# A change to a kernel

A Trainium2 kernel in raw Bass. Each change is traced through the code before it is run; then its result is given, and at the end why.

## The inputs

From the reference program:

~~~python
D_MODEL = 1024
BATCH = 1
SEQ = 1024
DEPTH = 1
DEC_BATCH = 8
DEC_SEQ = 8
PAST_LEN = 1024
PAGE_SIZE = 128
HEAD_DIM = 64
NSA_HEADS = 8
NSA_KV_HEADS = 2
NSA_GROUP = NSA_HEADS // NSA_KV_HEADS
CMP_BLOCK = 32
CMP_STRIDE = 16
CMP_HIDDEN = 2 * HEAD_DIM
SEL_BLOCK = 64
N_SELECT = 16
WINDOW = 512
FOX_HEADS = 8
N_BUCKETS = 32
MAX_DISTANCE = 128
D_FF = 2816
CONV_W = 3
PLE_DIM = 256
Q_BLOCK = 128
ALPHA = (2.0 * DEPTH) ** 0.25
BETA = (8.0 * DEPTH) ** -0.25
LN_EPS = 1e-5
NSA_Q_W = NSA_HEADS * HEAD_DIM
NSA_KV_W = NSA_KV_HEADS * HEAD_DIM
NSA_GATE_W = NSA_HEADS * 3
FOX_W = FOX_HEADS * HEAD_DIM
IN_SPLITS = (NSA_Q_W, 6 * NSA_KV_W, NSA_GATE_W, FOX_W, FOX_W, FOX_W, FOX_HEADS, D_MODEL, D_MODEL)
D_IN = sum(IN_SPLITS)
kernel_name = "hybrid_nsa_fox_decoder_step"
~~~

The reference program's inputs, by name, type and shape:

~~~text
x_prompt: float32 [1, 1024, 1024]
x_sample: float32 [8, 8, 1024]
p_prompt: float32 [1, 1, 1024, 256]
p_sample: float32 [1, 8, 8, 256]
cache_fox_kv: float32 [1, 80, 128, 2, 8, 64]
cache_fox_logf: float32 [1, 80, 128, 8]
cache_nsa_kv: float32 [1, 80, 128, 4, 2, 64]
state_nsa_win: float32 [1, 8, 512, 2, 2, 64]
state_ffn_conv: float32 [1, 8, 2, 2816]
page_table: int32 [8, 8]
w_in: float32 [1, 1024, 4896]
b_forget: float32 [1, 8]
nsa_cmp_pe: float32 [1, 2, 32, 64]
nsa_cmp_w1: float32 [1, 2, 32, 64, 128]
nsa_cmp_w2: float32 [1, 2, 128, 64]
rel_bias: float32 [32, 8]
w_branch_a: float32 [1, 512, 1024]
w_branch_b: float32 [1, 512, 1024]
w_out: float32 [1, 1024, 1024]
ln1_g: float32 [1, 1024]
ln1_b: float32 [1, 1024]
ln2_g: float32 [1, 1024]
ln2_b: float32 [1, 1024]
w_ffn_up: float32 [1, 1024, 2816]
w_ffn_gate: float32 [1, 1024, 2816]
ffn_conv_w: float32 [1, 3, 2816]
ffn_conv_b: float32 [1, 2816]
w_ffn_down: float32 [1, 2816, 1024]
w_ple: float32 [1, 256, 1024]
w_ple_gate: float32 [1, 1024, 1024]
~~~

## The kernel

This version passes the check below. Parts that the changes do not touch are left out, as marked.

~~~python
from contextlib import ExitStack
import concourse.bass as bass
from concourse import mybir
F32 = mybir.dt.float32
I32 = mybir.dt.int32
ALU = mybir.AluOpType
ACT = mybir.ActivationFunctionType
P = 128
D = 1024
KD = D // P
T = 1024
NREQ, TQ = 8, 8
# ... lines 13 to 18 left out
NTP = T // P
# ... lines 20 to 38 left out
NDIST = 1160
# ... lines 40 to 42 left out
CMP, SLC, WIN, FOX = 0, 1, 2, 3
def split(w, n=512):
    return [(s, min(n, w - s)) for s in range(0, w, n)]
# ... lines 46 to 48 left out
        self.ps = ctx.enter_context(nc.psum_tensor("ps", [P, 8, 512], F32))
        self.bank = self.ps[:].rearrange("p b n -> p (b n)")
# ... lines 51 to 58 left out
        return self.nc.dram_tensor(name, shape, F32, kind="Internal").ap()
# ... lines 60 to 103 left out
        for half in range(2):
# ... lines 105 to 114 left out
    nc, ps, bank = k.nc, k.ps, k.bank
    at = keep.early
# ... lines 117 to 270 left out
def bias_tile(io, h, masked, first, rows, width):
    row = io["bias_rows"][h if isinstance(h, int) else bass.ds(h, 1)]
    return bass.AP(row.tensor, row.offset + (NDIST if masked else 0) + DIST0 + first, [[2 * NDIST - 1, rows], [1, width]])
# ... lines 274 to 296 left out
def prepare_prompt(k, keep, io, rows):
    nc, ps, bank = k.nc, k.ps, k.bank
    rows_sync, rows_tensor, rows_scalar, rows_vector, rows_gpsimd = rows
    LOW, HIGH = 0, 7
    with ExitStack() as local:
# ... lines 302 to 319 left out
        pieces = split(2 * NDIST, 464)
# ... lines 321 to 364 left out
        def _(pe):
# ... lines 366 to 386 left out
            for n, (s, w_) in enumerate(pieces):
# ... lines 388 to 414 left out
        def _(act):
# ... lines 416 to 425 left out
            for n, (s, w_) in enumerate(pieces):
                act.wait_ge(table_ready, n + 1)
                nc.scalar.copy(rev[:, s:s + w_], ps[0:8, (LOW, HIGH)[n % 2], 0:w_]).then_inc(rev_done, 1)
            act.wait_ge(rev_done, len(pieces))
# ... lines 430 to 441 left out
            act.wait_ge(pb_saved, 1)
            for kv in range(2):
                nc.scalar.activation(cw.hid[:, kv].rearrange("p h n -> p (h n)"),
                                     ps[:, HIGH, kv * 2 * CMP_N:(kv + 1) * 2 * CMP_N], ACT.Gelu_apprx_tanh,
                                     bias=keep.cmp_bias[:, kv:kv + 1]).then_inc(hid_saved, 1)
            save(3)
        @block.vector
        def _(dve):
            rows_vector(dve)
            n = [0]
            def step(ins):
                n[0] += 1
                ins.then_inc(dve_step, 1)
                dve.wait_ge(dve_step, n[0])
            def save(g):
                dve.wait_ge(fox_ready, g + 1)
                nc.vector.tensor_scalar(keep.qfT[:, g, 0:726].rearrange("p (b n) -> p b n", b=2), ps[:, 1:3, 0:363], SCALE, None, ALU.mult)
                nc.vector.tensor_scalar(keep.qfT[:, g, 726:R], ps[:, 3, 0:R - 726], SCALE, None, ALU.mult).then_inc(fox_saved, 1)
            def turn_raw(c):
                for q in range(4):
                    for z_ in range(4):
                        rows = raw[z_ * 32:(z_ + 1) * 32, :, c].rearrange("p r t d -> p r (t d)")[:, :, q * 32:(q + 1) * 32]
                        ins = nc.vector.transpose(cw.rawT[q * 32:(q + 1) * 32, c].rearrange("p f (r z m) -> p r z m f", r=4, z=4)[:, :, z_],
                                                  rows.rearrange("p r (m f) -> p r m f", f=8))
                ins.then_inc(raw_turned, 1)
            def turn_logf():
                for q in range(2):
                    for z_ in range(4):
                        ins = nc.vector.transpose(
                            past[q * 32:(q + 1) * 32, 0:PAST].rearrange("p (c t) -> p c t", c=NPAGE)[:, :, z_ * 32:(z_ + 1) * 32],
                            logf_pages[z_ * 32:(z_ + 1) * 32, :, q * 32:(q + 1) * 32])
                ins.then_inc(past_a, 1)
            dve.wait_ge(bias_in, 48)
            dve.wait_ge(keep.pool_copied, 4 * NT)
            nc.vector.tensor_tensor(z[:], keep.ff[:], bf[:].rearrange("p (o h) -> p o h", o=1).broadcast_to([P, NT, 8]),
                                    ALU.add).then_inc(z_done, 1)
            dve.wait_ge(z_done, 1)
            nc.vector.tensor_scalar(neg_abs[:], z[:], -1.0, None, ALU.mult).then_inc(z_done, 1)
            dve.wait_ge(z_done, 2)
            nc.vector.tensor_tensor(neg_abs[:], neg_abs[:], z[:], ALU.min).then_inc(z_done, 1)
            dve.wait_ge(act_done, 2)
            step(nc.vector.tensor_scalar(w[:], e[:], 1.0, None, ALU.add))
            step(nc.vector.tensor_scalar(w[:], w[:], 1.0, TINY, ALU.subtract, ALU.max))
            step(nc.vector.reciprocal(w[:], w[:]))
            step(nc.vector.tensor_tensor(w[:], w[:], e[:], ALU.mult))
            step(nc.vector.tensor_tensor(w[:], w[:], ln[:], ALU.mult))
            step(nc.vector.tensor_scalar(z[:], z[:], 0.0, None, ALU.min))
            nc.vector.tensor_tensor(logf[:], z[:], w[:], ALU.subtract).then_inc(logf_done, 1)
            save(0)
            dve.wait_ge(logfT_done, 2)
            dve.wait_ge(table_set, 2)
            nc.vector.tensor_tensor_scan(neg_c[:], one[0:8].broadcast_to([8, T]), logfT[:, 0:T], 0.0, ALU.mult,
                                         ALU.subtract).then_inc(sums_done, 1)
            dve.wait_ge(cw_in, 16 * COMPRESSOR_DMAS)
            for l in range(16):
                for kv in range(2):
                    acc, row, weight = at.pe_sums[:, kv, :], cw.w1[:, kv, l, :], cw.pe[:, kv, l:l + 1]
                    if l == 0:
                        step(nc.vector.tensor_scalar(acc, row, weight, None, ALU.mult))
                    elif (l, kv) != (15, 1):
                        step(nc.vector.scalar_tensor_tensor(out=acc, in0=row, scalar=weight, in1=acc, op0=ALU.mult, op1=ALU.add))
                    else:
                        nc.vector.scalar_tensor_tensor(out=acc, in0=row, scalar=weight, in1=acc, op0=ALU.mult,
                                                       op1=ALU.add).then_inc(pe_weighted, 1)
            dve.wait_ge(raw_in, 16 * 8)
            for c in range(4):
                turn_raw(c)
            save(1)
            dve.wait_ge(pb_ready, 1)
            nc.vector.tensor_copy(keep.cmp_bias[:], ps[:, LOW, 0:2]).then_inc(pb_saved, 1)
            dve.wait_ge(keep.pages_in, 16 * NREQ * NPAGE)
            turn_logf()
            save(2)
            dve.wait_ge(past_a, 1)
            dve.wait_ge(new_in, 16 * NREQ)
            nc.vector.tensor_tensor_scan(past[:, 0:PAST + TQ], one[0:NREQ * 8].broadcast_to([NREQ * 8, PAST + TQ]), past[:, 0:PAST + TQ], 0.0,
                                         ALU.mult, ALU.subtract).then_inc(past_set, 1)
            dve.wait_ge(past_set, 1)
            nc.vector.tensor_copy(past[:, PAST + TQ:].rearrange("p (b t) -> p b t", t=TQ),
                                  past[:, PAST:PAST + TQ].rearrange("p (o t) -> p o t", o=1).broadcast_to([NREQ * 8, NREQ - 1, TQ])).then_inc(past_set, 1)
            dve.wait_ge(kcvc_ready, 1)
            nc.vector.tensor_copy(keep.kcT[:, 0:CMP_N], ps[:, HIGH, 0:CMP_N]).then_inc(kcvc_saved, 1)
            nc.vector.tensor_copy(keep.vc[0:CMP_N, :], ps[0:CMP_N, HIGH, HD:HD + P]).then_inc(kcvc_saved, 1)
class Pair:
    def __init__(self, n, turn, i, branch, j):
        self.n, self.turn, self.i, self.branch, self.j = n, turn, i, branch, j
        self.g = 2 * turn + j
        done = self.done = turn * NTP + TILE_ORDER.index(i)
        self.group = 4 * done + GROUPS.index(branch)
        if branch == CMP:
            self.k0, self.width = 0, 8 * i + 7
            self.slot, self.buf, self.freed = j, done % 2, self.group - 8 + 1
        else:
            big = BIG.index(branch)
            self.k0, self.width = 0, (i + 1) * P
            if branch == WIN:
                self.k0 = max(0, i - WINDOW // P) * P
                self.width = (i + 1) * P - self.k0
            self.slot = (6 * done + 2 * big + j) % 3
            self.buf = (3 * done + big) % 2
# ... lines 542 to 548 stand in the diff
ORDER = ((CMP, 0), (SLC, 0), (SLC, 1), (WIN, 0), (CMP, 1), (WIN, 1), (FOX, 0), (FOX, 1))
GROUPS, BIG = (SLC, CMP, WIN, FOX), (SLC, WIN, FOX)
PAIRS = [Pair((t * NTP + y) * 8 + x, t, i, br, j)
         for t in range(2) for y, i in enumerate(TILE_ORDER) for x, (br, j) in enumerate(ORDER)]
# ... lines 553 to 558 stand in the diff
def pair_no(turn, i, branch, j):
    return (turn * NTP + TILE_ORDER.index(i)) * 8 + ORDER.index((branch, j))
def prompt_attention(k, keep, io):
    nc, ps, bank = k.nc, k.ps, k.bank
    with ExitStack() as local:
        at = keep.early
        bias_slc, bias_win, bias_fox, diag_fox, causal = at.bias_slc, at.bias_win, at.bias_fox, at.diag_fox, at.causal
        probs, probs_cmp, nmax, sums = at.probs, at.probs_cmp, at.nmax, at.sums
        spare = keep.xT[:].rearrange("p c n -> p (c n)")
        probsT = spare[:, 0:8 * T].rearrange("p (b t h j q) -> p b t h j q", b=2, t=NTP, h=2, j=2)
        probsT_cmp = spare[:, 8 * T:9 * T].rearrange("p (b t h j q) -> p b t h j q", b=2, t=1, h=2, j=2)
        (mask_in, win_in, fox_in, scores_ready, half_max, logits_done, exp_done, guarded, inverse_ready,
         diag_ready, normed, turned_a, turned_b, saved_a, saved_b, pv_done, nsa_saved, fox_saved) = k.sems(
            "mask_in", "win_bias_in", "fox_bias_in", "scores_ready", "half_max", "logits_done",
            "exp_done", "sum_guarded", "inverse_ready", "diag_ready", "normed", "pa_turned_a", "pa_turned_b",
            "pa_saved_a", "pa_saved_b", "pv_done", "pa_nsa_saved", "pa_fox_saved")
        slc_in = keep.slc_in
        queries_ready, queries_a, queries_b = k.sems("fox3_ready", "fox3_saved_a", "fox3_saved_b")
        query_banks = TURN_BANKS
        keep.cw_in, = k.sems("cw_in_r")
        keep.k_in = k.sems(*(f"k_pages{s}_in" for s in range(4)))
        ahead = RequestLayout(keep, keep.arena)
        win_copied, zero_set = k.sems("win_copied", "zero_set")
# ... lines 582 to 588 stand in the diff
        def turned_of(p):
            return (probsT_cmp if p.branch == CMP else probsT)[:, p.buf]
        block = local.enter_context(nc.Block())
        @block.sync
        def _(sp):
            sp.dma_start(causal[:], io["c_causal"]).then_inc(mask_in, 16)
            for turn in range(2):
                if turn:
                    sp.wait_ge(logits_done, 2 * pair_no(0, LAST_TILE, CMP, 1) + 2)
                    slc_bias(sp, at, io, turn, slc_in)
                if turn:
                    sp.wait_ge(logits_done, 2 * pair_no(0, LAST_TILE, WIN, 1) + 2)
                for half in range(2):
                    for j in range(2):
                        sp.dma_start(bias_win[:, half, j, :],
                                     bias_tile(io, half * NG + 2 * turn + j, True, -WINDOW, P, WINDOW + P)).then_inc(win_in, 16)
                if turn:
                    sp.wait_ge(logits_done, 2 * pair_no(0, LAST_TILE, FOX, 1) + 2)
                for half in range(2):
                    for j in range(2):
                        row = io["neg_sums"][4 * turn + 2 * j + half:4 * turn + 2 * j + half + 1, :]
                        sp.dma_start(bias_fox[:, half, j, :], bass.AP(row.tensor, row.offset, [[0, P], [1, T]])).then_inc(fox_in, 16)
                if turn == 0:
                    sp.dma_start(io["o_win_sample"][:, 0:WINDOW - TQ, :],
                                 io["state_nsa_win"][0].rearrange("b t k h d -> b t (k h d)")[:, TQ:WINDOW, :]).then_inc(win_copied, 16)
                    sp.dma_start(io["o_win_sample"][:, WINDOW - TQ:WINDOW, :],
                                 io["o_win_rows"][T:R, :].rearrange("(b t) c -> b t c", t=TQ)).then_inc(win_copied, 16)
            for r in range(2):
                for h in range(8):
                    sp.dma_start(keep.gates_r[r * 64 + h * 8:r * 64 + h * 8 + 8, :, :],
                                 bass.AP(io["gate_rows"].tensor, r * TQ * 24 + h * 3,
                                         [[24, TQ], [24 * 2 * TQ, NREQ // 2], [1, 3]])).then_inc(win_copied, 16)
            keep.first_ids = {(0, r, p): sp.value_load(keep.page_ids[0:1, r * NPAGE + p:r * NPAGE + p + 1], min_val=0,
                                                       max_val=io["cache_fox_kv"].shape[1] - 1)
                              for r in range(2) for p in range(NPAGE)}
            rows = io["neg_rows"].rearrange("(b t) n -> b t n", t=TQ)
            for t in range(TQ):
                sp.dma_start(rows[:, t, :], io["neg_past"]).then_inc(win_copied, 16)
            sp.wait_ge(zero_set, 3)
            sp.dma_start(ahead.overlap[0:CMP_N, :], io["c_overlap"]).then_inc(keep.const_in, 16)
            for r in range(2):
                half = slice(r * 64, (r + 1) * 64)
                sp.dma_start(ahead.same[half, half], io["c_same"]).then_inc(keep.const_in, 16)
                sp.dma_start(ahead.block_no[half, :], io["c_block"]).then_inc(keep.const_in, 16)
                sp.dma_start(ahead.fox_new[half, 56 + 8 * r:64 + 8 * r], io["c_newmask"]).then_inc(keep.filled_in, 16)
            sp.wait_ge(win_copied, 16 * 26)
            sp.dma_start(ahead.neg_c, io["neg_rows"][0:P, :]).then_inc(keep.neg_c_in, 16)
            sp.wait_ge(logits_done, 2 * pair_no(1, LAST_TILE, CMP, 1) + 2)
            compressor_weights(sp, ahead, io, keep.cw_in)
            sp.wait_ge(logits_done, 2 * pair_no(1, LAST_TILE, WIN, 1) + 2)
            for p in range(4):
                key_pages(sp, ahead, io, keep.first_ids, 0, p, keep.k_in)
            sp.wait_ge(logits_done, 2 * NPAIR)
            for p in range(NPAGE):
                raw_page(sp, ahead, io, keep.first_ids, 0, 0, p, keep.raw_in)
# ... lines 644 to 654 stand in the diff
                        q = (keep.qfT if p.branch == FOX else keep.qT)[rows, p.g, p.i * P:(p.i + 1) * P]
                        if p.branch == FOX:
                            keys = keep.fkT[rows, p.g, cols]
                        elif p.branch == CMP:
                            keys = keep.kcT[rows, cols]
                        else:
                            keys = keep.keyT[rows, 0 if p.branch == SLC else 1, cols]
                        mm = pe.matmul(scores_at(p, half, s, w), q, keys, start=True, stop=True)
                        if s + w == p.width:
                            mm.then_inc(scores_ready, 1)
            def turn(p, c):
                t0, m = p.chunks[c]
                for half, turned, saved in ((0, turned_a, saved_b), (1, turned_b, saved_a)):
                    if c == 0:
                        pe.wait_ge(normed, 2 * p.n + half + 1)
                    if TURNED_BEFORE[p.n] + c + half >= 2:
                        pe.wait_ge(saved, TURNED_BEFORE[p.n] + c + half - 1)
                    for x, (kt, s, w) in enumerate(p.tiles[t0:t0 + m]):
                        mm = pe.transpose(ps[0:w, turn_bank(p, c, half), x * P:(x + 1) * P], probs_of(p, half, s, w), keep.ident[:])
                    mm.then_inc(turned, 1)
            def weighted_values(p, part):
                last = len(p.tiles) - 1
                cut = (last + 2) // 2
                some = list(enumerate(p.tiles))[part * cut:(part + 1) * cut]
                if p.branch != FOX and not some:
                    return
                pe.wait_ge(saved_a, TURNED_BEFORE[p.n + 1])
                pe.wait_ge(saved_b, TURNED_BEFORE[p.n + 1])
                turned = turned_of(p)
                done = p.done
                if p.branch == FOX:
                    if part == 0:
                        pe.wait_ge(nsa_saved, done + 1)
                    for j in (part,):
                        for x, (kt, s, w) in enumerate(p.tiles):
                            for half in range(2):
                                h = 2 * (2 * p.turn + j) + half
                                mm = pe.matmul(ps[half * HD:(half + 1) * HD, 6, 256 + j * P:256 + (j + 1) * P],
                                               keep.fv[:, kt, h * HD:(h + 1) * HD], turned[:, x, half, j, :],
                                               start=(x == 0), stop=(x == last))
                else:
                    if p.branch == SLC and part == 0 and done:
                        pe.wait_ge(fox_saved, done)
                    for x, (kt, s, w) in some:
                        for half in range(2):
                            v = keep.vc[0:w, :] if p.branch == CMP else (keep.v_slc if p.branch == SLC else keep.v_win)[:, kt, :]
                            mm = pe.matmul(ps[half * HD:(half + 1) * HD, 6, 0:256], v[:, half * HD:(half + 1) * HD],
                                           turned[0:w, x, half].rearrange("p j q -> p (j q)"),
                                           start=(p.branch == SLC and x == 0), stop=(p.branch == WIN and x == last))
                if part == 1 if p.branch == FOX else some[-1][0] == last:
                    mm.then_inc(pv_done, 1)
            def values_beside(n):
                for part in (1, 0):
                    q = n - 1 - part
                    if 0 <= q < NPAIR and PAIRS[q].j == 1:
                        weighted_values(PAIRS[q], part)
            def last_queries(b):
                t0, n = BLOCKS[b]
                for c in range(KD):
                    mm = pe.matmul(ps[:, query_banks[b], 0:n], query_place(keep, FOX, NG - 1)[:, c, :], keep.xT[:, c, t0:t0 + n],
                                   start=(c == 0), stop=(c == KD - 1))
                mm.then_inc(queries_ready, 1)
            pe.wait_ge(keep.wf_in[NG - 1], 16)
            scores(PAIRS[0])
            scores(PAIRS[1])
            last_queries(0)
            scores(PAIRS[2])
            last_queries(1)
            last_queries(2)
            pe.wait_ge(queries_a, 1)
            pe.wait_ge(queries_b, 1)
            for p in PAIRS:
                if p.n == 1:
                    pe.wait_ge(queries_a, 2)
                turn(p, 0)
                if p.n + AHEAD < NPAIR:
                    scores(PAIRS[p.n + AHEAD])
                values_beside(p.n)
                if len(p.chunks) > 1:
                    turn(p, 1)
# ... lines 735 to 737 left out
        def _(dve):
            def logits(p):
                if p.i == FIRST_TILE:
                    if p.branch in (SLC, CMP):
                        dve.wait_ge(slc_in[p.j], 32 * p.turn + 32)
                    elif p.j == 0:
                        dve.wait_ge(win_in if p.branch == WIN else fox_in, 64 * p.turn + 64)
                if p.j == 0 and p.branch == FOX:
                    dve.wait_ge(diag_ready, p.done + 1)
                for half in range(2):
# ... lines 748 to 750 left out
                    if p.branch == FOX:
                        first = p.width - P
# ... lines 753 to 757 left out
                        nc.vector.tensor_tensor_reduce(dst[:, first:], scores_at(p, half, first, P), diag_fox[:, p.done % 2, 2 * half + p.j, :],
                                                       -1.0, part if first else FLOOR, ALU.add, ALU.min, low).then_inc(logits_done, 1)
                        continue
                    if p.branch == SLC:
                        bias = bias_slc[:, half, p.j, T - p.width:T]
                    elif p.branch == WIN:
                        bias = bias_win[:, half, p.j, WINDOW + P - p.width:WINDOW + P]
                    else:
                        first = T - P + 31 - p.i * P
                        bias = bias_slc[:, half, p.j, first:first + 16 * (p.width - 1) + 1:16]
                    nc.vector.tensor_tensor_reduce(dst, scores_at(p, half), bias, -1.0, FLOOR, ALU.add, ALU.min,
                                                   low).then_inc(logits_done, 1)
# ... lines 770 to 787 left out
            for p in PAIRS[0:AHEAD]:
                logits(p)
            invert(PAIRS[0])
            invert(PAIRS[1])
            save_queries(0)
            save_queries(2)
            for p in PAIRS:
                save(p, 0)
                if p.n + AHEAD < NPAIR:
                    logits(PAIRS[p.n + AHEAD])
                if len(p.chunks) > 1:
                    save(p, 1)
                if p.n + AHEAD - 1 < NPAIR:
                    invert(PAIRS[p.n + AHEAD - 1])
        @block.scalar
        def _(act):
            def exps(p, half):
                act.wait_ge(logits_done, 2 * p.n + half + 1)
# ... lines 806 to 816 left out
            def save_out(p):
                heads, cols = slice(2 * p.turn, 2 * p.turn + 2), slice(p.i * P, (p.i + 1) * P)
                act.wait_ge(pv_done, p.group + 1)
                if p.branch == WIN:
                    nc.scalar.copy(keep.qT[:, heads, cols], ps[:, 6, 0:256].rearrange("p (j q) -> p j q", j=2)).then_inc(nsa_saved, 1)
                elif p.branch == FOX:
                    nc.scalar.copy(keep.qfT[:, heads, cols], ps[:, 6, 256:512].rearrange("p (j q) -> p j q", j=2)).then_inc(fox_saved, 1)
            for p in PAIRS[0:AHEAD]:
# ... lines 825 to 830 left out
            for p in PAIRS:
                save(p, 0)
                if p.n + AHEAD - 1 < NPAIR:
                    exps(PAIRS[p.n + AHEAD - 1], 1)
                if len(p.chunks) > 1:
                    save(p, 1)
                if p.n + AHEAD < NPAIR:
                    exps(PAIRS[p.n + AHEAD], 0)
                q = PAIRS[p.n - VALUES_BEHIND] if p.n >= VALUES_BEHIND else None
                if q and q.j == 1 and q.branch in (WIN, FOX):
                    save_out(q)
            save_out(PAIRS[-1])
        @block.gpsimd
        def _(pool):
            def set_diagonal(p):
                if p.i == FIRST_TILE:
                    pool.wait_ge(fox_in, 64 * p.turn + 64)
                if p.done % NTP >= 2:
                    pool.wait_ge(logits_done, 2 * pair_no(p.turn, TILE_ORDER[p.done % NTP - 2], FOX, 1) + 2)
# ... lines 850 to 859 left out
            for p in PAIRS:
                if p.branch == WIN and p.j == 0:
                    set_diagonal(p)
                pool.wait_ge(inverse_ready, p.n + 1)
                for half in range(2):
                    x = probs_of(p, half)
                    gate = 1.0 if p.branch == FOX else keep.gates[:, p.i, half * 12 + p.g * 3 + p.branch:half * 12 + p.g * 3 + p.branch + 1]
# ... lines 867 to 979 left out
        self.engine = [e for _, _, e in self.order]
# ... lines 981 to 1001 left out
        at = cut(arena)
# ... lines 1003 to 1025 left out
        at = cut(xT)
# ... lines 1027 to 1061 left out
def request_attention(k, keep, io, arena, x_back, m_there):
    nc, ps, bank = k.nc, k.ps, k.bank
# ... lines 1064 to 1067 left out
    at, ahead = RequestLayout(keep, arena), Layout(keep, arena)
    cache_pages = io["cache_fox_kv"].shape[1]
    raw_in, neg_c_in, const_in, queries_ready, neg_c_ready = keep.raw_in, keep.neg_c_in, keep.const_in, keep.queries_ready, keep.neg_c_ready
    over = [s for s in k.live if s not in (keep.cw_in, *keep.k_in, raw_in, neg_c_in, const_in, queries_ready, neg_c_ready)]
# ... lines 1072 to 1086 left out
    with nc.Block() as block:
# ... lines 1088 to 1154 left out
        def _(pool):
# ... lines 1156 to 1168 left out
            k.retire(over)
# ... lines 1170 to 1656 left out
def trunk(k, keep, io, arena, x_back, m_there):
    nc, ps, bank = k.nc, k.ps, k.bank
    x = keep.xT
    with ExitStack() as local:
        def sb(name, shape):
            return local.enter_context(nc.sbuf_tensor(name, shape, F32))
        at = Layout(keep, arena)
# ... lines 1664 to 2001 left out
        def _(dve):
# ... lines 2003 to 2051 left out
            def convolve(c2, j):
# ... lines 2053 to 2061 left out
                base = 12 * c2 + 2 * j
# ... lines 2063 to 2065 left out
                dve.wait_ge(conv_step, base + 1)
# ... lines 2067 to 2069 left out
                dve.wait_ge(conv_step, base + 2)
# ... lines 2071 to 2226 left out
        at = keep.early = EarlyLayout(arena)
# ... lines 2228 to 2247 left out
        row = np.where(masked, 32, bucket(dist))
# ... lines 2249 to 2252 left out
    row = np.arange(64)
# ... lines 2254 to 2281 left out
    for name, shape in _OUTS:
# ... lines 2283 to 2295 left out
~~~

## The check

Each version is built for the chip and then run in the instruction-level simulator with its race detector on. The run must end, and the outputs must be finite and agree with the reference within bounds. A version can fail by a data race, a semaphore race, a deadlock, NaN or inf, wrong values, a read of memory that it has not written, or a refusal by the build. The simulator fills memory that was never written with NaN and refuses most reads of bytes that still belong to an earlier tile. The race detector takes semaphore waits and drains, with what follows from them, as order. Queue order serves between TensorE's matmuls and transposes, except in the row-tile case below; on another engine it does not order a compute instruction's write after an earlier compute instruction's read, whatever the distance. It also counts as data races, when nothing orders them, two engines on one PSUM bank and 32-partition quadrant, reads included; two matmuls from different row tiles of one tiling mode into one bank and quadrant; and two Pool instructions in which different Q7 cores both read or both write the same 16 partitions, the cores being counted from each operand's start partition. A wait on an engine's compute instruction covers its earlier compute instructions. Most reads of SBUF or PSUM bytes last written under another tensor's name are refused, padding included.

## Change 1, to the kernel above

~~~diff
--- before.py
+++ after.py
@@ -542,7 +542,7 @@
             before = GROUPS.index(BIG[big - 2]) + 4 * (done - (big < 2))
             self.freed = before + 1
         self.tiles = [(self.k0 // P + t, s, w) for t, (s, w) in enumerate(split(self.width, P))]
-        self.wide = self.width > 512
+        self.banks = (0, 1) if self.width > 512 else ((n + 1) % 2,)
         self.chunks = split(len(self.tiles), 4)
 TILE_ORDER = (6, 0, 5, 1, 4, 2, 3, 7)
 FIRST_TILE, LAST_TILE = TILE_ORDER[0], TILE_ORDER[-1]
@@ -553,6 +553,8 @@
 NPAIR, AHEAD, VALUES_BEHIND = len(PAIRS), 3, 2
 TURNED_BEFORE = [sum(len(q.chunks) for q in PAIRS[:n]) for n in range(NPAIR + 1)]
 FOX_SPLITS = [sum(q.branch == FOX and q.i > 0 for q in PAIRS[:n]) for n in range(NPAIR + 1)]
+def bank_free(p, b):
+    return max((q.n + 1 for q in PAIRS[:p.n] if b in q.banks), default=0)
 TURN_BANKS = (4, 5, 7)
 def turn_bank(p, c, half):
     return TURN_BANKS[(2 * (TURNED_BEFORE[p.n] + c) + half) % 3]
@@ -582,7 +584,7 @@
         (keep.raw_in, keep.neg_c_in, keep.const_in, keep.filled_in, keep.queries_ready, keep.neg_c_ready) = k.sems(
             "raw_in_r", "neg_c_in", "const_in_r", "filled_in", "queries_ready", "neg_c_ready")
         def scores_at(p, half, s=0, w=None):
-            base = half * 1024 + (0 if p.wide else (p.n % 2) * 512)
+            base = half * 1024 + p.banks[0] * 512
             return bank[:, base + s:base + s + (p.width if w is None else w)]
         def probs_of(p, half, s=0, w=None):
             return (probs_cmp if p.branch == CMP else probs)[:, p.slot, half, s:s + (p.width if w is None else w)]
@@ -644,11 +646,9 @@
         @block.tensor
         def _(pe):
             def scores(p):
-                wait_for = p.n if p.wide or (p.n and PAIRS[p.n - 1].wide) else p.n - 1
-                if wait_for > 0:
-                    pe.wait_ge(logits_done, 2 * wait_for)
-                pieces = split(p.width)
-                for s, w in pieces:
+                for b, (s, w) in zip(p.banks, split(p.width)):
+                    if bank_free(p, b):
+                        pe.wait_ge(logits_done, 2 * bank_free(p, b))
                     cols = slice(p.k0 + s, p.k0 + s + w)
                     for half in range(2):
                         rows = slice(half * HD, (half + 1) * HD)
~~~

### Trace

1. The diff, hunk by hunk.
- Hunk 1: `self.wide` becomes `self.banks`: `(0, 1)` for width above 512, otherwise `((n + 1) % 2,)`.
- Hunk 2: new `bank_free(p, b)`: one more than the number of the last earlier pair that has `b` in its `banks`, or 0.
- Hunk 3: `scores_at` takes `base = half * 1024 + p.banks[0] * 512`. Touches PSUM banks 0 to 3 through `bank`.
- Hunk 4: `scores` drops the single wait on `logits_done` and waits once per piece, for `2 * bank_free(p, b)`.

2. Addresses. A bank holds 512 fp32 columns. Half 0 uses banks 0 and 1, half 1 uses banks 2 and 3. So `b = 0` means banks 0 and 2, `b = 1` means banks 1 and 3. For a wide pair `banks[0] = 0`, base is `half * 1024` as before; piece `s = 0` lands in b 0 and piece `s = 512` in b 1, matching the `zip`. The widest pair is 1024 columns, which gives 2 pieces, so `zip` drops none. A narrow pair has 1 piece and 1 bank. Writer and reader both go through `scores_at`, so they agree on the address. Each matmul stays inside one bank.

3. Widths. `TILE_ORDER` starts with i = 6. Pair 0 is CMP, width 8·6+7 = 55, banks (1,). Pairs 1 and 2 are SLC, width 896, wide. Pair 3 is WIN: k0 = (6−4)·128 = 256, width 896−256 = 640, wide. Pair 4 is CMP, banks ((4+1)%2,) = (1,). Pairs 5, 6, 7 are wide (640, 896, 896). Tile i = 0 gives pairs 8 to 15, all narrow (7 or 128): banks 1, 0, 1, 0, 1, 0, 1, 0. Tile i = 5 begins with pair 16, CMP, bank 1, then pair 17, width 768.

4. Semaphore meaning. `logits(p)` ends each half with `.then_inc(logits_done, 1)`, and `exps` waits for `2 * p.n + half + 1`. So `logits_done >= 2 * (q.n + 1)` means both halves of pair q have been read by VectorE. For FOX the increment sits on the diagonal instruction; the lines before it (753 to 757) are left out. The check counts a wait on an engine's compute instruction as covering its earlier compute instructions.

5. Waits, run by hand.
- Pair 0: bank_free = 0, no wait. Writes banks 1 and 3.
- Pair 1, piece 0: no earlier pair uses b 0, no wait. Writes banks 0 and 2. Piece 1: pair 0 uses b 1, wait 2.
- Pair 2: both pieces wait 4. Pair 3: both 6.
- Pair 4: b 1, last user pair 3, wait 8.
- Pair 5: piece 0, last user of b 0 is pair 3, wait 8; piece 1, last user pair 4, wait 10.
- Pair 8: b 1, wait 16. Pair 9: b 0, last user pair 7, wait 16. Pair 10: b 1, pair 8, wait 18.
- Pair 17: piece 0, pair 15, wait 32; piece 1, pair 16, wait 34.
- Pair 127 (FOX, i = 7, width 1024): both pieces wait 254.
Is any bank overwritten before its previous reader is done? Each piece waits for the logits of the last pair with that b, both halves. Earlier users were read earlier on VectorE and are covered by the same wait. The write after read is closed by `pe.wait_ge(logits_done, 2 * bank_free(p, b))`.

6. Two engines on one bank. While TensorE writes piece 0 of pair 5 into banks 0 and 2, VectorE may read pair 4, 55 columns in banks 1 and 3: different banks. When VectorE starts half 0 of a wide pair (banks 0, 1), `scores_ready` has come from the last piece for half 0, under `if s + w == p.width`, and TensorE may still write bank 3 only. The increments still come two per pair, half 0 then half 1. The wait on `scores_ready` in lines 748 to 750 is left out. The next pair's writes into banks 0 to 3 wait for the full count of step 5.

7. Row tiles. `rows = slice(half * HD, ...)` puts half 0 on partitions 0 to 63 and half 1 on 64 to 127, so these are two row tiles. The Trainium skill, page "PSUM — Partial Sum Buffer", states that different row tiles may not write one bank at once. Half 0 only ever writes banks 0 and 1, half 1 only banks 2 and 3, so no bank sees both tiles, whatever the parity.

8. Deadlock. The old wait was `2 * p.n` or `2 * (p.n - 1)`. The new value is at most `2 * p.n`. For a narrow pair after a narrow pair, the two have opposite parity, so the last user of b is at most pair n−2: wait at most `2 * (n - 1)`, as before. For a narrow pair after a wide one it is `2 * n`, as before. For a wide pair the wait before piece 1 is for an earlier pair's logits, which need only that pair's `scores_ready`, already issued. No wait is stronger than the old one and none depends on a later TensorE instruction, so no cycle is added.

9. Waits that went away. Old pair 1 waited for 2 before any matmul; now its piece 0 runs at once. Did that wait also order its inputs or banks 0 and 2? The inputs `keep.qT` and `keep.keyT` come from earlier blocks, as do those of pair 0, which never had a wait on `logits_done`. Banks: pair 0 first wrote banks 0 and 2; now banks 1 and 3 (pair 0) and 0 and 2 (pair 1) are all written with no wait on `logits_done`. In `prepare_prompt`, `save(g)` reads `ps[:, 1:3, ...]` and `ps[:, 3, ...]` on VectorE, and ScalarE's last act is `save(3)`, whose body is left out. The old code's unwaited write hit bank 2, inside that same range 1 to 3, and bank 0 (`LOW`). `prompt_attention` opens its own `nc.Block()`, and VectorE's last reads of bank 7 in the earlier block meet `last_queries` with no printed wait between them, so the order across the boundary comes from outside the printed lines. What a block boundary orders is not printed, and the Trainium skill does not say.

10. FOX queries. Which pair reads `keep.qfT[..., g = 3]`, saved in part by `save_queries`? Pairs with turn 1, j 1, from n = 71 on. TensorE has passed `pe.wait_ge(queries_a, 2)` at p.n == 1 and `queries_b` before that. `save_out` overwrites `qT` and `qfT` columns of tile i only after `pv_done`, which TensorE raises after the scores of those pairs in program order, so the looser waits leave it untouched.

11. Accumulation bits. Every scores matmul has `start=True, stop=True` and overwrites its own columns; banks 4 to 7 are not touched by the change.

12. Weighing. No fault was found in the printed lines. Addresses agree between writer and reader, each bank's reuse waits for its last reader, and no wait grew. The riskiest new access inside the block is piece 0 of a wide pair after a narrow one (pairs 1, 5, 17), running beside VectorE's read of b 1; it is closed by `(n + 1) % 2`, which puts the CMP pairs at even n in b 1, and by the per-bank wait before piece 1. The open point is pair 0's first write to banks 1 and 3 across the block boundary, which rests on what that boundary orders. The version is expected to pass.

Verdict before the run: it passes the check (chance of passing: 87 in 100).

### Result

The version passed the check.

## Why change 1 passed

A near version failed with a data race:

~~~text
PsumBankConflict: PSUM bank conflict (core 0): DVE READ(ps) and the earlier PE WRITE(ps) both use PSUM bank 1, partitions 0-31, and nothing orders them: the earlier instruction is PE instruction #521 and engine DVE is only synchronized with PE instructions through #517.
Prior Instruction I-3005 :  PE Matmult out=[dt.float32@ps_set+512:[[4096, 128], [1, 384]]] in=[dt.float32@arena_set+28160:[[33416, 64], [1, 384]], dt.float32@qT_set+768:[[4352, 64], [1, 128]]] start_tensor_calc=True stop_tensor_calc=True tile_size=(64, 128) tile_position=(0, 0)  update:S[scores_ready]++1
[cut]
~~~

From that version to this one:

~~~diff
--- before.py
+++ after.py
@@ -523,5 +523,4 @@
             nc.vector.tensor_copy(keep.kcT[:, 0:CMP_N], ps[:, HIGH, 0:CMP_N]).then_inc(kcvc_saved, 1)
             nc.vector.tensor_copy(keep.vc[0:CMP_N, :], ps[0:CMP_N, HIGH, HD:HD + P]).then_inc(kcvc_saved, 1)
-CMP_PLACE = 1024 - 64
 class Pair:
     def __init__(self, n, turn, i, branch, j):
@@ -544,5 +543,5 @@
             self.freed = before + 1
         self.tiles = [(self.k0 // P + t, s, w) for t, (s, w) in enumerate(split(self.width, P))]
-        self.at = CMP_PLACE if branch == CMP else 0 if self.width > 512 else j * 512
+        self.banks = (0, 1) if self.width > 512 else ((n + 1) % 2,)
         self.chunks = split(len(self.tiles), 4)
 TILE_ORDER = (6, 0, 5, 1, 4, 2, 3, 7)
@@ -555,7 +554,6 @@
 TURNED_BEFORE = [sum(len(q.chunks) for q in PAIRS[:n]) for n in range(NPAIR + 1)]
 FOX_SPLITS = [sum(q.branch == FOX and q.i > 0 for q in PAIRS[:n]) for n in range(NPAIR + 1)]
-def scores_free(p):
-    over = [q.n + 1 for q in PAIRS[:p.n] if q.at < p.at + p.width and p.at < q.at + q.width]
-    return max(over, default=0)
+def bank_free(p, b):
+    return max((q.n + 1 for q in PAIRS[:p.n] if b in q.banks), default=0)
 TURN_BANKS = (4, 5, 7)
 def turn_bank(p, c, half):
@@ -587,5 +585,5 @@
             "raw_in_r", "neg_c_in", "const_in_r", "filled_in", "queries_ready", "neg_c_ready")
         def scores_at(p, half, s=0, w=None):
-            base = half * 1024 + p.at
+            base = half * 1024 + p.banks[0] * 512
             return bank[:, base + s:base + s + (p.width if w is None else w)]
         def probs_of(p, half, s=0, w=None):
@@ -649,8 +647,7 @@
         def _(pe):
             def scores(p):
-                if scores_free(p):
-                    pe.wait_ge(logits_done, 2 * scores_free(p))
-                pieces = split(p.width)
-                for s, w in pieces:
+                for b, (s, w) in zip(p.banks, split(p.width)):
+                    if bank_free(p, b):
+                        pe.wait_ge(logits_done, 2 * bank_free(p, b))
                     cols = slice(p.k0 + s, p.k0 + s + w)
                     for half in range(2):
~~~

The rule comes from the Trainium skill, "PSUM — Partial Sum Buffer", and the message applies it: two engines on one bank and quadrant collide even at disjoint columns, so the guard must go by bank.

The tightest place is pair 1 (SLC, width 896) after pair 0 (CMP, width 55, banks 1 and 3). Its first piece fills banks 0 and 2 unwaited. Its second piece enters banks 1 and 3 behind `pe.wait_ge(logits_done, 2 * bank_free(p, b))`, here 2: VectorE has read both halves of pair 0.

The near version guarded by columns. `CMP_PLACE = 1024 - 64` put pair 0 at columns 960 to 1014, in bank 1 for half 0. Pair 1 covers columns 0 to 895, so `q.at < p.at + p.width` (960 < 896) fails, `scores_free` returns 0 and nothing waits.

I-3005 is pair 1's second piece, half 0: `ps_set+512`, 384 columns, `qT_set+768` (i = 6, g = 0). The message is cut before the read; it is likely `logits` of pair 0, half 0, which fits #517 lying four instructions before #521. By the skill, such an overlap raises `PSUM_COLLISION` on trn2; neither version was run on a chip.

The trace in hindsight. Steps 5 and 6 decided it: per-bank waits (pair 1's second piece waits for 2) and disjoint banks for the unwaited piece. All counts of steps 3, 5, 8 and 10 recount correctly.

Step 9 is false at "meet `last_queries` with no printed wait between them": `last_queries(2)` writes bank 7 after `scores(PAIRS[2])`, which waits for `logits_done` at 4, a VectorE increment covering its earlier reads. Step 8 is false at "need only that pair's `scores_ready`": `logits` also waits on `slc_in`, `win_in`, `fox_in` or `diag_ready`, and in the loop it stands behind `save(p, 0)` in VectorE's queue. The step's conclusion holds because no wait grew.

Steps 4, 6 and 10 rested on left-out lines (the FOX reads, the `scores_ready` wait, `save_queries`), and step 9 on what the block boundary orders. The pass settles, for the simulator, that the first writes of pairs 0 and 1 to banks 0 to 3 are ordered after `prepare_prompt`.

To carry over. When a change loosens the waits between a matmul's PSUM writes and another engine's reads of a neighbouring tile, check that each wait is derived from the bank (and quadrant) each piece lands in, not from overlap of column ranges.
